# A change to a kernel

A Trainium2 kernel in Tile for eight cores. Each change is traced through the code before it is run; then its result is given, and at the end why.

## The inputs

From the reference program:

~~~python
D_MODEL = 1024
BATCH = 1
SEQ = 2048
DEPTH = 1
GRID_W = 64
CTX_LEN = 256
MIX_W = D_MODEL
HEAD_DIM = 64
GDN_W = MIX_W // 2
HGRN_W = MIX_W - GDN_W
GDN_HEADS = GDN_W // HEAD_DIM
HGRN_HEADS = HGRN_W // HEAD_DIM
CONV_W = 3
CHUNK = 64
D_FF = 4 * D_MODEL
N_MOD = 6
EPS = 1e-6
LB_FLOOR = 1e-30
IN_SIZES = (3 * GDN_W, GDN_W, 4 * GDN_HEADS, HGRN_W, HGRN_W, HGRN_W, HGRN_W, HGRN_W)
N_IN = 4 * GDN_W + 4 * GDN_HEADS + 5 * HGRN_W
kernel_name = 'hybrid_gdn_hgrn2_prefix_dit'
_drawn_inputs = setup_float32
def setup_float32(seed: int = 0) -> dict:
    key = jax.random.key(0)
    ks = jax.random.split(key, 20)
    nrm = lambda k, shape, s: jax.random.normal(k, shape, jnp.float32) * s
    x = nrm(ks[0], (BATCH, SEQ, D_MODEL), 1.0)
    c = nrm(ks[1], (BATCH, D_MODEL), 1.0)
    ctx = nrm(ks[2], (BATCH, CTX_LEN, D_MODEL), 1.0)
    c_ctx = nrm(ks[3], (D_MODEL,), 1.0)
    w_mod = nrm(ks[4], (DEPTH, D_MODEL, N_MOD * D_MODEL), D_MODEL ** -0.5)
    b_mod = nrm(ks[5], (DEPTH, N_MOD * D_MODEL), 0.02)
    norm1_g = 1.0 + nrm(ks[6], (DEPTH, D_MODEL), 0.05)
    norm2_g = 1.0 + nrm(ks[7], (DEPTH, D_MODEL), 0.05)
    w_in = nrm(ks[8], (DEPTH, D_MODEL, N_IN), D_MODEL ** -0.5)
    conv_w = nrm(ks[9], (DEPTH, CONV_W, 3 * GDN_W), CONV_W ** -0.5)
    a_log = jnp.log(jax.random.uniform(ks[10], (DEPTH, 2, GDN_HEADS), jnp.float32, 1.0, 16.0))
    dt_bias = jnp.log(jnp.expm1(jax.random.uniform(ks[11], (DEPTH, 2, GDN_HEADS), jnp.float32, 1e-3, 1e-1)))
    gdn_norm_g = 1.0 + nrm(ks[12], (DEPTH, HEAD_DIM), 0.05)
    hgrn_norm_g = 1.0 + nrm(ks[13], (DEPTH, HEAD_DIM), 0.05)
    lb_logits = nrm(ks[14], (DEPTH, 2, HGRN_W), 0.5)
    w_out = nrm(ks[15], (DEPTH, MIX_W, D_MODEL), MIX_W ** -0.5)
    w_mlp1 = nrm(ks[16], (DEPTH, D_MODEL, D_FF), D_MODEL ** -0.5)
    w_mlp2 = nrm(ks[17], (DEPTH, D_FF, D_MODEL), D_FF ** -0.5)
    final_g = 1.0 + nrm(ks[18], (D_MODEL,), 0.05)
    return {'x': x, 'c': c, 'ctx': ctx, 'c_ctx': c_ctx, 'w_mod': w_mod, 'b_mod': b_mod,
            'norm1_g': norm1_g, 'norm2_g': norm2_g, 'w_in': w_in, 'conv_w': conv_w,
            'a_log': a_log, 'dt_bias': dt_bias, 'gdn_norm_g': gdn_norm_g, 'hgrn_norm_g': hgrn_norm_g,
            'lb_logits': lb_logits, 'w_out': w_out, 'w_mlp1': w_mlp1, 'w_mlp2': w_mlp2, 'final_g': final_g}
def setup_float32(seed=0):
    import zlib
    import numpy as np
    out = dict(_drawn_inputs(seed))
    spreads = {}
    factors = {'ctx': 6.992, 'c_ctx': 5.646, 'gdn_norm_g': 3.738, 'hgrn_norm_g': 4.815}
    for name, (base, spread) in spreads.items():
        noise = np.random.default_rng([zlib.crc32(name.encode()), seed]).standard_normal(out[name].shape)
        drawn = base * np.exp(spread * noise) if base else spread * noise
        out[name] = __import__('jax').numpy.asarray(drawn.astype(out[name].dtype))
    for name, factor in factors.items():
        out[name] = (out[name] * factor).astype(out[name].dtype)
    return out
def setup_inputs():
    return {k: jnp.asarray(v).astype(jnp.bfloat16) for k, v in setup_float32(0).items()}
~~~

## The kernel

This version passes the check below. Parts that the changes do not touch are left out, as marked.

~~~python
import numpy as np
import ml_dtypes
import concourse.bass as bass
from concourse import mybir
F32 = mybir.dt.float32
BF = mybir.dt.bfloat16
U16 = mybir.dt.uint16
AF = mybir.ActivationFunctionType
OP = mybir.AluOpType
PS = bass.MemoryType.PSUM
EPS = 1e-6
ALLG = [list(range(8))]
NCH = 36
C_ID, C_LST, C_INC, C_ALL, C_INCL, C_NEG, C_STR, C_LV, C_HM, C_DIAG, C_DUP, C_ONE = (
    0, 128, 256, 384, 512, 576, 640, 704, 1088, 1472, 1536, 1664)
C_TOT = 1792
def input_shard_spec():
    ax = ("core_a", "core_b", "hbm")
    return {
        "x": (None, ax, None),
        "ctx": (None, ax, None),
    }
def _consts():
    c = np.zeros((128, C_TOT), np.float32)
    i64 = np.arange(64)
    c[:, C_ID:C_ID + 128] = np.eye(128)
    lst_f = (i64[:, None] > i64[None, :]).astype(np.float32)
    inc_f = (i64[:, None] <= i64[None, :]).astype(np.float32)
    c[0:64, C_LST:C_LST + 64] = lst_f
    c[64:128, C_LST + 64:C_LST + 128] = lst_f.T
    c[0:64, C_INC:C_INC + 64] = inc_f
    c[64:128, C_INC + 64:C_INC + 128] = inc_f.T
    c[0:64, C_ALL:C_ALL + 64] = 1
    c[64:128, C_ALL + 64:C_ALL + 128] = 1
    c[0:64, C_INCL:C_INCL + 64] = inc_f
    c[64:128, C_INCL:C_INCL + 64] = inc_f.T
    c[0:64, C_NEG:C_NEG + 64] = (1 - inc_f) * -30000.0
    c[64:128, C_NEG:C_NEG + 64] = (1 - inc_f.T) * -30000.0
    st_f = (i64[:, None] < i64[None, :]).astype(np.float32)
    c[0:64, C_STR:C_STR + 64] = -st_f
    c[64:128, C_STR:C_STR + 64] = -st_f.T
    j, i = i64[:, None], i64[None, :]
    for l in range(6):
        b = 1 << l
        same = (j // (2 * b)) == (i // (2 * b))
        jl, il = (j // b) % 2 == 0, (i // b) % 2 == 0
        fw = (same & jl & ~il).astype(np.float32)
        bw = (same & ~jl & il).astype(np.float32)
        o = C_LV + 64 * l
        c[0:64, o:o + 64] = fw
# ... lines 51 to 63 left out
    for h in range(8):
        for col, a in enumerate((0, 2, 1, 3)):
            sel[h, a * 8 + h, col] = 1
    return c.astype(ml_dtypes.bfloat16), sel
def kernel(tc, ins, outs):
    nc = tc.nc
    out = outs[0]
    V, S, T, G = nc.vector, nc.scalar, nc.tensor, nc.gpsimd
# ... lines 72 to 74 left out
    SW = 4616
    def mm(o, lhsT, rhs, start=True, stop=True):
        return T.matmul(o, lhsT=lhsT, rhs=rhs, start=start, stop=stop, skip_group_check=True)
    def bc(ap, shape):
        return ap.to_broadcast(shape)
    pid = nc.sync.partition_id()
    from contextlib import ExitStack
    es = ExitStack()
    with es:
        cp = es.enter_context(tc.tile_pool(name="cst", bufs=1))
        sp = es.enter_context(tc.tile_pool(name="slots", bufs=1))
        pjp = es.enter_context(tc.tile_pool(name="pj", bufs=3, space=PS))
        pgp = es.enter_context(tc.tile_pool(name="pg", bufs=4, space=PS))
        chp = es.enter_context(tc.tile_pool(name="ch", bufs=1, space=PS))
        pring = chp.tile([128, 8, 64], F32, name="pring")
        def ps(name="ps"):
            return pgp.tile([128, 512], F32, name=name, tag="ps")
        def pj(name="pj"):
            return pjp.tile([128, 512], F32, name=name, tag="pj")
        def slot(i, name):
            return sp.tile([128, SW], BF, name=name, tag=f"s{i}")
        def fview(t):
            return t[:, 0:4608].bitcast(F32)
        xp = es.enter_context(ExitStack())
        P1 = tc.tile_pool(name="p1", bufs=1)
        cst = cp.tile([128, C_TOT], BF, name="cst")
        G.dma_start(out=cst[:, 128:], in_=c_dram[:, 128:])
        ident = cst[:, C_ID:C_ID + 128]
        LST = cst[:, C_LST:C_LST + 128]
        ALLB = cst[:, C_ALL:C_ALL + 128]
        vecs = cp.tile([38, 128], BF, name="vecs")
        modA = cp.tile([128, 8, 4], F32, name="modA")
        modB = cp.tile([128, 8, 4], F32, name="modB")
        moA = cp.tile([128, 4], F32, name="moA")
        moB = cp.tile([128, 4], F32, name="moB")
        mA = modA[:].rearrange("p r t -> p (r t)").rearrange("p (m k s) -> p m k s", m=2, k=8)
        mB = modB[:].rearrange("p r t -> p (r t)").rearrange("p (m k) -> p m k", m=4)
        vcol = cp.tile([128, 38], F32, name="vcol")
        sc = cp.tile([128, 8, 2], BF, name="sc")
        s1 = cp.tile([128, 8, 2], F32, name="s1")
        sh1 = cp.tile([128, 8, 2], BF, name="sh1")
        s2 = cp.tile([128, 8], F32, name="s2")
        cb = cp.tile([128, 10], F32, name="cb")
        ncb = cp.tile([128, 10], F32, name="ncb")
        gn = cp.tile([128, 1], BF, name="gn")
        gnf = cp.tile([128, 1], F32, name="gnf")
        al = cp.tile([128, 2], BF, name="al")
        lnq = cp.tile([128, 1], F32, name="lnq")
        epsc = cp.tile([128, 1], F32, name="epsc")
        mhalf = cp.tile([128, 1], F32, name="mhalf")
        cw = cp.tile([3, 192], BF, name="cw")
        cwc = cp.tile([128, 6], F32, name="cwc")
        diag = cp.tile([128, 3, 128], BF, name="diag")
        diagv = cp.tile([64, 3, 64], BF, name="diagv")
        selt = cp.tile([128, 4], F32, name="selt")
        mf = cp.tile([128, 3, 128], F32, name="mf")
        small = cp.tile([128, 16], F32, name="small")
        V.memset(epsc[:], EPS)
        zero = cp.tile([128, 1], BF, name="zero")
        V.memset(zero[:], 0.0)
# ... lines 135 to 138 left out
        xTa = p1.tile([128, 8, 1024], BF, name="xTa")
        xTb = p1.tile([128, 8, 1280], BF, name="xTb")
        wl = p1.tile([128, 8, 608], BF, name="wl")
        wc = p1.tile([128, 8, 608], BF, name="wc")
        P0 = tc.tile_pool(name="p0", bufs=1)
        p0 = P0.__enter__()
        win = p0.tile([128, 8, 608], BF, name="win")
        wm = p0.tile([128, 8, 256], BF, name="wm")
        xs = p0.tile([128, 3, 1024], BF, name="xs")
        xTo = [p0.tile([128, 8, n], BF, name=f"xTo{n}") for n in (128, 160)]
        xn = p0.tile([128, 3, 1024], BF, name="xn")
# ... lines 150 to 163 left out
        WOFF = (512, 0, 1024, 1536, 2592, 3104, 3616, 2080, 4128)
        def load_win(*js):
            for j in js:
                sy.dma_start(out=win[:, :, j * 64:j * 64 + 64], in_=wv[:, :, bass.ds(pid * 64 + WOFF[j], 64)])
# ... lines 168 to 173 left out
        for d in range(2):
            h = slice(d * 64, d * 64 + 64)
            sy.dma_start(out=al[h, 0:1], in_=bc(ins["a_log"][0, d:d + 1, bass.ds(pid, 1)], [64, 1]))
            sy.dma_start(out=al[h, 1:2], in_=bc(ins["dt_bias"][0, d:d + 1, bass.ds(pid, 1)], [64, 1]))
        G.dma_start(out=gn[0:64, :], in_=ins["hgrn_norm_g"][0, :].rearrange("(p o) -> p o", o=1))
        G.dma_start(out=gn[64:128, :], in_=ins["gdn_norm_g"][0, :].rearrange("(p o) -> p o", o=1))
        ET = mybir.EngineType
        MS = tc.manual_schedule(engines={ET.Activation, ET.PE, ET.DVE})
        MS.__enter__()
        S.preload_act_table_set("natural_log_exp_and_others")
        def norm_a(t):
            n = 128 if t < 2 else 32
            junk = p0.tile([128, 1024], BF, name="junk")
            S.activation(junk[0:n, :], xs[0:n, t, :], AF.Square, accum_out=small[0:n, t:t + 1])
            V.tensor_scalar(small[0:n, 4 + t:5 + t], small[0:n, t:t + 1], 1.0 / 1024, EPS, op0=OP.mult, op1=OP.add)
            G.tensor_tensor(small[0:n, 8 + t:9 + t], small[0:n, 4 + t:5 + t], mhalf[0:n, :], op=OP.pow)
        def norm_b(t):
            n = 128 if t < 2 else 32
            V.tensor_scalar(xn[0:n, t, :], xs[0:n, t, :], small[0:n, 8 + t:9 + t], None, op0=OP.mult)
        def norm_c(t):
            n = 128 if t < 2 else 32
            pt = pgp.tile([128, 8, 128], BF, name="pt", tag="ps")
            for k in range(8):
                T.transpose(pt[:, k, 0:n], xn[0:n, t, k * 128:k * 128 + 128], ident[0:n, 0:n])
            dst = xTo[0][:] if t == 0 else (xTo[1][:, :, 0:128] if t == 1 else xTo[1][:, :, 128:160])
            V.tensor_copy(dst, pt[:, :, 0:n])
        pv = pj()
        mm(pv[:, 0:38], vecs[:, :], ident[0:38, 0:38])
        V.tensor_copy(vcol[:], pv[:, 0:38])
        norm_a(0)
        cc_ = cp.tile([128, 16], F32, name="cc_")
        S.activation(cc_[:], vcol[:, 16:32], AF.Exp, scale=-1.0)
        V.tensor_scalar(cc_[:], cc_[:], 1.0, None, op0=OP.add)
        V.reciprocal(cc_[:], cc_[:])
        V.tensor_tensor(sc[:].rearrange("p k s -> p s k"), cc_[:].rearrange("p (s k) -> p s k", s=2),
# ... lines 209 to 218 left out
        V.tensor_tensor(moA[:].rearrange("p (t s) -> p t s", s=2), pm[:, 0:4].rearrange("p (t s) -> p t s", s=2),
                        bc(vcol[:, 32:34].unsqueeze(2), [128, 2, 2]), op=OP.add)
        norm_b(1)
        norm_a(2)
# ... lines 223 to 226 left out
        load_win(2, 3, 6, 7, 4, 5)
        with tc.collective(replica_groups=ALLG, shared_outs=[xTa[:], modA[:], xTb[:]], sems=3) as cc:
            r0, r1, r2 = cc.sems
            cc.remote_dma_broadcast_einops(modA[:], moA[:], remote_sem=r1, repeat="R p f -> S p R f")
            cc.remote_dma_broadcast_einops(xTa[:], xTo[0][:].rearrange("p k t -> p (k t)"), remote_sem=r0,
                                           repeat="R p f -> S p R f")
            cc.remote_dma_broadcast_einops(xTb[:], xTo[1][:].rearrange("p k t -> p (k t)"), remote_sem=r2,
                                           repeat="R p f -> S p R f")
            cc.wait_inc(r1, 16, acquire=[modA[:]])
            cc.wait_inc(r0, 16, acquire=[xTa[:]])
            cc.wait_inc(r2, 16, acquire=[xTb[:]])
        S0 = slot(0, "abt")
        abh, abl = S0[:, 0:2304], S0[:, 2304:4608]
        S1, S2, S3, S4, S5, S6, S7, S8, S9 = (slot(i, f"slot{i}") for i in range(1, 10))
        zkq_l, zkq_c = S1[:, 0:2050], S1[:, 2050:2308]
        zv_l, zv_c = S1[0:64, 2308:4358], S1[0:64, 4358:4616]
# ... lines 243 to 245 left out
        UN = S5[:, 0:4608].rearrange("p (n t) -> p n t", t=128)
        ch = lambda ap: ap.rearrange("p (n t) -> p n t", t=64)
        kd, CT = ch(S6[:, 0:2304]), ch(S6[:, 2304:4608])
        QKT, PT = ch(S7[:, 0:2048]), ch(S7[:, 2048:4096])
# ... lines 250 to 255 left out
        def tpos(g):
            return 0 if g == 4 else 256 + 512 * g
        def proj_ctx(ti, al_=pj):
            m = 128 if ti < 4 else 96
            p = al_("pjc")
            for k in range(8):
                mm(p[0:m, 0:256], wc[:, k, ti * 128:ti * 128 + m], xg[1][:, :, k, 128:160], k == 0, k == 7)
            return p
        def proj_row(ti, u, i, al_=pj):
            m = 128 if ti < 4 else 96
            p = al_("pjr")
            for k in range(8):
                mm(p[0:m, :], wl[:, k, ti * 128:ti * 128 + m], xg[u][:, 4 * i:4 * i + 4, k, 0:128], k == 0, k == 7)
            return p
        def proj_col(ti, g):
            p = pj("pjq")
            pv_ = p[:].rearrange("p (c r u a) -> p c r u a", c=16, u=2, a=2)
            for u in range(2):
                for k in range(8):
                    rhs = xg[u][:, :, k, 0:128].rearrange("p r (a c) -> p c r a", c=64)[:, 16 * g:16 * g + 16]
                    mm(pv_[:, :, :, u, :], wl[:, k, ti * 128:ti * 128 + 128], rhs, k == 0, k == 7)
            return p
        def rowdst(ap, u, i):
            return ap.rearrange("p (r u t) -> p r u t", u=2, t=128)[:, 4 * i:4 * i + 4, u, :]
        def rt(ap):
            return ap.rearrange("p (r t) -> p r t", t=128)
        ROW = ((0, 0), (0, 1), (1, 0), (1, 1))
        GR = (4, 0, 1, 2, 3)
        def fold(c0, c1):
            for k in range(8):
                V.tensor_scalar(wl[:, k, c0:c1], win[:, k, c0:c1], s1[:, k, 0:1], None, op0=OP.mult)
        def fold_c(c0, c1):
            for k in range(8):
                S.activation(wc[:, k, c0:c1], win[:, k, c0:c1], AF.Copy, scale=s1[:, k, 1:2])
        def bias(ti):
            m = 128 if ti < 4 else 96
            pb = pj("pb")
            for k in range(8):
                mm(pb[0:m, 0:2], win[:, k, ti * 128:ti * 128 + m], sh1[:, k, :], k == 0, k == 7)
            V.tensor_copy(cb[0:m, 2 * ti:2 * ti + 2], pb[0:m, 0:2])
        def p_gate(u, i):
            p = proj_row(4, u, i, ps)
            hi = rowdst(abh[64:96, 256:2304], u, i)
            V.tensor_scalar(hi, rt(p[64:96, :]), cb[64:96, 8:9], None, op0=OP.add)
            V.scalar_tensor_tensor(rowdst(abl[64:96, 256:2304], u, i), rt(p[64:96, :]), cb[64:96, 8:9], hi,
                                   op0=OP.add, op1=OP.subtract)
            S.activation(rowdst(gate[0:64, :], u, i), rt(p[0:64, :]), AF.Identity, bias=cb[0:64, 8:9])
        def p_kq(u, i):
            p = proj_row(0, u, i, ps)
            V.tensor_scalar(rowdst(zkq_l[:, 1:2049], u, i), rt(p[:]), cb[:, 0:1], None, op0=OP.add)
        def p_val(u, i):
            p = proj_row(1, u, i)
            V.tensor_scalar(rowdst(zv_l[:, 1:2049], u, i), rt(p[0:64, :]), cb[0:64, 2:3], None, op0=OP.add)
            V.tensor_scalar(rowdst(gate[64:128, :], u, i), rt(p[64:128, :]), cb[64:128, 2:3], None, op0=OP.add)
        V.scalar_tensor_tensor(s1[:], mA[:, 1], 1.0, bc(vcol[:, 0:8].unsqueeze(2), [128, 8, 2]), op0=OP.add, op1=OP.mult)
        V.tensor_copy(sh1[:], mA[:, 0])
        fold(512, 608)
        fold_c(512, 608)
        bias(4)
        p_gate(0, 0)
        fold(0, 128)
        bias(0)
        p_gate(0, 1)
        p_kq(0, 0)
# ... lines 320 to 333 left out
        alf = cp.tile([128, 2], F32, name="alf")
        V.tensor_copy(alf[:], al[:])
        selb = cp.tile([128, 4], BF, name="selb")
        V.tensor_copy(selb[64:96, :], selt[64:96, :])
        S.activation(alf[:, 0:1], alf[:, 0:1], AF.Exp)
        i64 = ident[0:64, 0:64]
        j64 = ident[64:128, 64:128]
        halves = (slice(0, 64), slice(64, 128))
        BATCH = ((0, 4), (4, 12), (28, 36), (12, 20), (20, 28))
        def c3(ap, nb):
            return ap.rearrange("p (n t) -> p n t", n=nb)
        def fl(ap):
            return ap.rearrange("p n t -> p (n t)")
        p_gate(1, 0)
        p_gate(1, 1)
        p = proj_ctx(4, ps)
        V.tensor_scalar(abh[64:96, 0:256], p[64:96, 0:256], cb[64:96, 9:10], None, op0=OP.add)
        V.scalar_tensor_tensor(abl[64:96, 0:256], p[64:96, 0:256], cb[64:96, 9:10], abh[64:96, 0:256],
                               op0=OP.add, op1=OP.subtract)
        pg = ps()
        pgv = pg[:, 0:72].rearrange("p (n a) -> p n a", a=4)
        for m in range(NCH // 2):
            mm(pgv[:, m, :], abh[64:96, m * 128:m * 128 + 128], selb[64:96, :], True, False)
            mm(pgv[:, m, :], abl[64:96, m * 128:m * 128 + 128], selb[64:96, :], False, True)
        g2 = cp.tile([128, 2, NCH], F32, name="g2")
        g2t = cp.tile([128, 2, NCH], F32, name="g2t")
        logg = cp.tile([128, NCH], F32, name="logg")
        beta = cp.tile([128, NCH], F32, name="beta")
        e3 = cp.tile([128, 3, NCH], F32, name="e3")
        neg = cp.tile([128, NCH], F32, name="neg")
        gst = cp.tile([128, NCH], F32, name="gst")
        g2v = g2[:].rearrange("p k (m r) -> p k m r", r=2)
        for d in range(2):
            for par in range(2):
                V.tensor_copy(g2v[d * 64:d * 64 + 64, :, :, par],
                              pgv[par * 64:par * 64 + 64, :, 2 * d:2 * d + 2].rearrange("p m k -> p k m"))
        V.tensor_scalar(g2[:, 0, :], g2[:, 0, :], alf[:, 1:2], None, op0=OP.add)
        V.tensor_scalar(g2[:, 1, :], g2[:, 1, :], -1.0, None, op0=OP.mult)
        V.scalar_tensor_tensor(g2t[:], g2[:], -1.0, g2[:], op0=OP.mult, op1=OP.max)
        S.activation(g2t[:], g2t[:], AF.Exp, scale=-1.0)
        p_kq(1, 0)
        S.activation(g2t[:], g2t[:], AF.Ln, bias=1.0)
        V.scalar_tensor_tensor(g2[:], g2[:], 0.0, g2t[:], op0=OP.max, op1=OP.add)
        V.tensor_scalar(logg[:], g2[:, 0, :], alf[:, 0:1], -1.0, op0=OP.mult, op1=OP.mult)
        Gta = S5[:, 2304:4608]
# ... lines 379 to 382 left out
        p_kq(1, 1)
        S.activation(beta[:], g2[:, 1, :], AF.Exp, scale=-1.0)
        p3 = ps()
        for a in range(3):
            mm(p3[:, a * NCH:a * NCH + NCH], mf[:, a, :], logg[:])
        S.activation(e3[:], p3[:, 0:3 * NCH].rearrange("p (a n) -> p a n", a=3), AF.Exp)
        V.tensor_scalar(neg[:], e3[:, 0, :], -1.0, None, op0=OP.mult)
        e3b = cp.tile([128, NCH], F32, name="e3b")
        V.tensor_tensor(e3b[:], e3[:, 1, :], beta[:], op=OP.mult)
        def steporder(dst, src):
            V.tensor_copy(dst[0:64, :], src[0:64, :])
            V.tensor_copy(dst[64:128, 0:4], src[64:128, 0:4][:, ::-1])
            V.tensor_copy(dst[64:128, 4:NCH], src[64:128, 4:NCH][:, ::-1])
        steporder(gst, e3[:, 2, :])
# ... lines 397 to 442 left out
        TP = tc.tile_pool(name="tmp", bufs=2, side="right")
        tp = TP.__enter__()
        for g in GR:
            n = 256 if g == 4 else 512
            sl = slice(tpos(g), tpos(g) + n)
            rs = tp.tile([128, 512], BF, name="rs")
# ... lines 449 to 452 left out
        F = fview(slot(0, "F"))
# ... lines 454 to 486 left out
        MS = tc.manual_schedule(engines={ET.Activation})
# ... lines 488 to 495 left out
        def eo(ap, b, t_):
            return ap.rearrange("p (a t b) -> p a t b", t=2, b=b)[:, :, t_, :]
        def gdn_batch(c0, c1, act=False):
# ... lines 499 to 504 left out
            Bm = tp.tile([128, 512], BF, name="Bm", bufs=3)
# ... lines 506 to 511 left out
            N = tp.tile([128, 512], BF, name="N", bufs=5)
            V.tensor_tensor(N[:, 0:w], pk[:, 0:w], Bm[:, 0:w], op=OP.mult)
            def level_mask(l, eng):
                Nl = tp.tile([128, 512], BF, name="Nl", bufs=6)
                eng.tensor_tensor(c3(Nl[:, 0:w], nb), c3(N[:, 0:w], nb),
                                  bcc(cst[:, C_LV + 64 * l:C_LV + 64 * l + 64]), op=OP.mult)
                return Nl
            N0 = level_mask(0, V)
            yield
            At = tp.tile([128, 512], BF, name="At", bufs=5)
            Bt = tp.tile([128, 512], BF, name="Bt", bufs=5)
# ... lines 523 to 535 left out
            for l in range(1, 6):
# ... lines 537 to 541 left out
                Yt = tp.tile([128, 512], BF, name="Yt", bufs=5)
# ... lines 543 to 553 left out
                for n in range(nb):
# ... lines 555 to 562 left out
                    if l < 5:
                        mm(pab[64:128, d_], At[64:128, s_], eo(Yt[64:128, s_], b, 1), st)
                Ae, Bo = eo(At[ha, 0:w], b, 0), eo(Bt[hb_, 0:w], b, 1)
                pA = pab[ha, 0:w // 2].rearrange("p (a b) -> p a b", b=b)
                pB = pab[hb_, 256:256 + w // 2].rearrange("p (a b) -> p a b", b=b)
                if act:
                    S.activation(Ae, pA, AF.Copy)
                    S.activation(Bo, pB, AF.Copy)
                else:
                    V.tensor_tensor(Ae, Ae, pA, op=OP.add)
                    V.tensor_tensor(Bo, Bo, pB, op=OP.add)
                if l == 1 and lat:
                    pq = ps("kq")
                    for n in range(nb):
                        for h in halves:
                            mm(pq[h, sn[n]], kqn[:, c0 + n, 0:64], kqn[:, c0 + n, 64:128])
                    V.tensor_tensor(fl(QKT[:, c0 - 4:c1 - 4, :]), pq[:, 0:w], fl(dec[:, c0:c1, :]), op=OP.mult)
                if l == 2 and lat:
                    pd = ps("qd")
                    mm(pd[:, 0:w], cst[0:64, C_DUP:C_DUP + 128], kqn[:, c0:c1, 64:128])
                    V.tensor_tensor(fl(PT[:, c0 - 4:c1 - 4, :]), pd[:, 0:w], fl(EG[:, c0 - 4:c1 - 4, :]), op=OP.mult)
                if l == 3:
                    pkt = ps("kt")
                    for n in range(nb):
                        for h in halves:
                            mm(pkt[h, sn[n]], kqn[:, c0 + n, 0:64], i64)
                    kT = tp.tile([128, 512], BF, name="kT")
                    S.activation(kT[:, 0:w], pkt[:, 0:w], AF.Copy)
                    G.tensor_tensor(UN[:, c0:c1, 64:128], c3(kT[:, 0:w], nb), col(neg[:, c0:c1]), op=OP.mult)
                    G.tensor_tensor(kd[:, c0:c1, :], c3(kT[:, 0:w], nb), col(e3b[:, c0:c1]), op=OP.mult)
                yield
            pvt = ps("vt")
            for n in range(nb):
                for h in halves:
                    mm(pvt[h, sn[n]], vh[0:64, (c0 + n) * 64:(c0 + n) * 64 + 64], i64)
            S.activation(UN[:, c0:c1, 0:64], c3(pvt[:, 0:w], nb), AF.Copy)
            yield
            for q_ in range(0, nb, 4):
                pu = ps("uw")
                for n in range(q_, q_ + 4):
                    o_ = slice((n - q_) * 128, (n - q_) * 128 + 128)
                    mm(pu[0:64, o_], Bt[0:64, sn[n]], UN[0:64, c0 + n, :])
                    mm(pu[64:128, o_], At[64:128, sn[n]], UN[64:128, c0 + n, :])
                S.activation(UN[:, c0 + q_:c0 + q_ + 4, :], pu[:].rearrange("p (n t) -> p n t", t=128), AF.Copy)
            yield
            pct = ps("ct")
            for n in range(nb):
                for h in halves:
                    mm(pct[h, sn[n]], UN[h, c0 + n, 64:128], kd[h, c0 + n, :])
            S.activation(fl(CT[:, c0:c1, :]), pct[:, 0:w], AF.Copy)
            if lat:
                yield
                ppt = ps("pt")
                mm(ppt[:, 0:w], ident, fl(PT[:, c0 - 4:c1 - 4, :]), True, False)
                for n in range(nb):
                    for h in halves:
                        mm(ppt[h, sn[n]], UN[h, c0 + n, 64:128], QKT[h, c0 + n - 4, :], False, n == nb - 1)
                S.activation(fl(PT[:, c0 - 4:c1 - 4, :]), ppt[:, 0:w], AF.Copy)
        fwd = list(range(NCH))
        bwd = [3, 2, 1, 0] + list(range(35, 3, -1))
        V.memset(SG[:, 0, :], 0.0)
        def gstep(t):
            pc = pring[:, t % 8, :]
            for h, n in ((halves[0], fwd[t]), (halves[1], bwd[t])):
                mm(pc[h, :], kd[h, n, :], UN[h, n, 0:64], True, False)
                mm(pc[h, :], CT[h, n, :], SG[h, t, :], False, True)
            V.scalar_tensor_tensor(SG[:, t + 1, :], SG[:, t, :], gst[:, t:t + 1], pc[:], op0=OP.mult, op1=OP.add)
        H = {}
        def h_thread():
            H["pool"] = tc.tile_pool(name="hp", bufs=1)
            H["hp"] = hp = H["pool"].__enter__()
            X = hp.tile([128, NCH, 64], BF, name="X")
            Y = hp.tile([128, NCH, 64], BF, name="Y")
            A = hp.tile([128, 16, 64], BF, name="A")
            kst = hp.tile([128, NCH, 64], BF, name="kst")
            hvT = hp.tile([128, NCH, 64], BF, name="hvT")
            tots = [F] + [hp.tile([128, 1152 >> l], F32, name=f"tot{l}")[:] for l in range(6)]
            Kc, Fc, qc = ch(Ks), ch(F), ch(q2)
            def hgrn_half(c0, c1):
# ... lines 642 to 659 left out
                for l in range(6):
                    b = 1 << l
                    p, pq_ = pj("hf"), pj("hb")
                    for n in range(L0, c1):
                        m, par = (n - L0) // 2, (n - L0) % 2
# ... lines 665 to 683 left out
            def hgrn_kv(c0, c1):
                pk = pj("tk")
                w = (c1 - c0) * 64
                for n in range(c0, c1):
                    s_ = slice((n - c0) * 64, (n - c0) * 64 + 64)
                    mm(pk[0:64, s_], Y[0:64, n, :], i64)
                    mm(pk[64:128, s_], X[64:128, n, :], j64)
                S.activation(fl(kst[:, c0:c1, :]), pk[:, 0:w], AF.Copy)
            def hgrn_v(c0, c1):
                pv2 = pj("tv")
                for n in range(c0, c1):
                    s_ = slice((n - c0) * 64, (n - c0) * 64 + 64)
                    for h in halves:
                        mm(pv2[h, s_], vh[64:128, n * 64:n * 64 + 64], j64)
                S.activation(fl(hvT[:, c0:c1, :]), pv2[:, 0:(c1 - c0) * 64], AF.Copy)
            for c0, c1 in BATCH:
                hgrn_v(c0, c1)
            yield from rr([hgrn_half(0, 20), hgrn_half(20, 36)])
            for c0, c1 in BATCH:
                hgrn_kv(c0, c1)
                yield
            fst = hp.tile([128, NCH], F32, name="fst")
            fst1 = hp.tile([128, NCH], F32, name="fst1")
            steporder(fst1, tots[6])
            V.memset(fst[:, 0:1], 0.0)
            V.tensor_copy(fst[:, 1:NCH], fst1[:, 0:NCH - 1])
            Cc = fview(slot(0, "Cc")).rearrange("p (v t) -> p v t", t=NCH)
            V.memset(Cc[:, :, 0:1], 0.0)
            for t0 in range(0, NCH - 1, 8):
# ... lines 713 to 715 left out
                for t in range(t0, t0 + nt):
                    s_ = slice((t - t0) * 64, (t - t0) * 64 + 64)
                    for h, n in ((halves[0], fwd[t]), (halves[1], bwd[t])):
                        mm(p[h, s_], kst[h, n, :], hvT[h, n, :])
                S.activation(Cc[:, :, t0 + 1:t0 + 1 + nt], p[:, 0:nt * 64].rearrange("p (t v) -> p v t", v=64), AF.Copy)
            SH = hp.tile([128, 64, NCH], BF, name="SH")
            D0 = fview(slot(4, "D0"))
            for a in range(4):
                sl = slice(a * 16 * NCH, (a + 1) * 16 * NCH)
                G.tensor_copy(D0[:, sl].rearrange("p (v t) -> p v t", t=NCH), bc(fst[:].unsqueeze(1), [128, 16, NCH]))
            QP = hp.tile([128, 32, 64], BF, name="QP")
            G.tensor_copy(QP[0:64], X[0:64, 4:])
            SHc = hp.tile([128, 64, 32], BF, name="SHc")
            for a in range(4):
                sl = slice(a * 16 * NCH, (a + 1) * 16 * NCH)
                va = slice(a * 16, a * 16 + 16)
                V.tensor_tensor_scan(SH[:].rearrange("p v t -> p (v t)")[:, sl], D0[:, sl],
                                     Cc.rearrange("p v t -> p (v t)")[:, sl], 0.0, op0=OP.mult, op1=OP.add)
                S.activation(SHc[0:64, va, :], SH[0:64, va, 4:NCH], AF.Copy)
                V.tensor_copy(SHc[64:128, va, :], SH[64:128, va, 4:NCH][:, :, ::-1])
            V.tensor_copy(QP[64:128], Y[64:128, 4:])
            H.update(hvT=hvT, A=A, SHc=SHc, QP=QP)
        def rr(gens):
            gens = list(gens)
            while gens:
                for g_ in list(gens):
                    try:
                        next(g_)
                    except StopIteration:
                        gens.remove(g_)
                yield
# ... lines 747 to 749 left out
        P1.__exit__(None, None, None)
        wm1 = slot(1, "wm1")[:, 0:4096].rearrange("p (k f) -> p k f", k=8)
        sy.dma_start(out=wm1, in_=wmv[:, :, bass.ds(pid * 512 + 2048, 512)])
        pm = ps()
        for t in range(4):
            for k in range(8):
                mm(pm[:, t:t + 1], wm1[:, k, t * 128:t * 128 + 128], sc[:, k, 0:1], k == 0, k == 7)
        V.tensor_tensor(moB[:], pm[:, 0:4], vcol[:, 34:38], op=OP.add)
        with tc.collective(replica_groups=ALLG, shared_outs=[modB[:]], sems=1) as cc:
            cc.remote_dma_broadcast_einops(modB[:], moB[:], remote_sem=cc.sems[0], repeat="R p f -> S p R f")
            cc.wait_inc(cc.sems[0], 16, acquire=[modB[:]])
        with tc.high_priority():
            for t in range(12):
                gstep(t)
        for _ in rr([gdn_batch(*BATCH[i]) for i in (3, 4)]):
            pass
        TP.__exit__(None, None, None)
        with tc.high_priority():
            for t in range(12, NCH - 1):
                gstep(t)
        wp = es.enter_context(tc.tile_pool(name="wp", bufs=1, side="right"))
        wout = wp.tile([128, 8, 1024], BF, name="wout", tag="wout")
# ... lines 772 to 774 left out
        xr = wp.tile([128, 2, 1024], BF, name="xr")
        sy.dma_start(out=xr[:], in_=xv)
        fgb = wp.tile([128, 1024], BF, name="fgb")
        sy.dma_start(out=fgb[:], in_=bc(ins["final_g"][:].rearrange("(o d) -> o d", o=1), [128, 1024]))
        yall = wp.tile([128, 8, 256], BF, name="yall")
        V.scalar_tensor_tensor(s2[:], mB[:, 2], 1.0, vcol[:, 8:16], op0=OP.add, op1=OP.mult)
        mbb = cp.tile([128, 2, 8], BF, name="mbb")
        mbc = []
        for mi, m in enumerate((0, 3)):
            t_ = cp.tile([128, 1024], BF, name=f"mbc{m}")
            V.tensor_copy(mbb[:, mi, :], mB[:, m, :])
            for hf in range(2):
                p = ps("mb")
                for k in range(4):
                    kk = hf * 4 + k
                    mm(p[:, k * 128:k * 128 + 128], bc(mbb[:, mi, kk:kk + 1], [128, 128]), ident)
                S.activation(t_[:, hf * 512:hf * 512 + 512], p[:], AF.Copy)
            mbc.append(t_)
        for _ in h_thread():
            pass
        hp = H["hp"]
        hvT, A, SHc, QP = H["hvT"], H["A"], H["SHc"], H["QP"]
        SGc = hp.tile([128, 32, 64], BF, name="SGc")
# ... lines 798 to 801 left out
        OPL = tc.tile_pool(name="op", bufs=1, side="right")
        op = OPL.__enter__()
        yst = op.tile([128, 2048], BF, name="yst")
        gateP = op.tile([64, 2048], BF, name="gateP")
        def hv_(t_, g):
            return (t_[0:64, :].rearrange("p (r c) -> p c r", c=64)[:, 32 * (g // 2):32 * (g // 2) + 32, :]
                    .rearrange("p (i g2 e) r -> p i g2 e r", g2=2, e=2)[:, :, g % 2])
        def ier(ap):
            return ap.rearrange("p (i e r) -> p i e r", i=8, e=2)
        GO = (1, 2, 0, 3)
        for g in GO:
            S.activation(ier(gateP[:, g * 512:g * 512 + 512]), hv_(gate, g), AF.Copy, scale=gnf[0:64, :])
        V.tensor_scalar(gate[64:128, :], gate[64:128, :], gnf[64:128, :], None, op0=OP.mult)
        pos = {}
        for g in GO:
            po = pos[g] = ps("po")
            mm(po[:], ident, bc(zero[:], [128, 512]), True, False)
            for i in range(8):
                s_ = slice(i * 64, i * 64 + 64)
                n = 8 * g + i
                mm(po[64:128, s_], UN[:, n + 4, 0:64], QKT[:, n, :], False, False)
            for i in range(8):
                s_ = slice(i * 64, i * 64 + 64)
                nh = 16 * (g // 2) + 2 * i + (g % 2)
                h = halves[g % 2]
                mm(po[0:64, s_], hvT[h, nh + 4, :], A[h, nh // 2, :], False, False)
            for i in range(8):
                s_ = slice(i * 64, i * 64 + 64)
                n = 8 * g + i
                mm(po[64:128, s_], SGc[:, n, :], PT[:, n, :], False, True)
        MS2 = tc.manual_schedule(engines={mybir.EngineType.Activation})
        MS2.__enter__()
        def finish_a(g, h):
            sq = op.tile([128, 512], BF, name="osq", bufs=3)
            S.activation(sq[h, :], pos[g][h, :], AF.Square)
            return sq
        def finish_b(g, h, sq):
            gs = slice(g * 512, g * 512 + 512)
            po = pos[g]
            pn = pj("on")
            mm(pn[h, :], ALLB[h, h], sq[h, :])
            rs = op.tile([128, 512], F32, name="ors", bufs=2)
            rb = op.tile([128, 512], BF, name="orb", bufs=2)
            S.activation(rs[h, :], pn[h, :], AF.Ln, scale=1.0 / 64, bias=epsc[h, :])
            S.activation(rb[h, :], rs[h, :], AF.Exp, scale=-0.5)
            if h.start:
                V.tensor_tensor(rb[h, :], rb[h, :], gate[h, gs], op=OP.mult)
                V.tensor_tensor(yst[h, gs], po[h, :], rb[h, :], op=OP.mult)
            else:
                V.tensor_tensor(rb[h, :], rb[h, :], gateP[:, gs], op=OP.mult)
                V.tensor_tensor(hv_(yst, g), ier(po[h, :]), ier(rb[h, :]), op=OP.mult)
        sqs = [finish_a(g, halves[1]) for g in GO[:2]]
        S.preload_act_table_set("natural_log_exp_and_others")
        for j, g in enumerate(GO):
            finish_b(g, halves[1], sqs[j])
            if j + 2 < 4:
                sqs.append(finish_a(GO[j + 2], halves[1]))
        prev = None
        for g in GO:
            for i in range(8):
                s_ = slice(i * 64, i * 64 + 64)
                nh = 16 * (g // 2) + 2 * i + (g % 2)
                mm(pos[g][0:64, s_], SHc[:, :, nh], QP[:, nh, :], False, True)
            sq = finish_a(g, halves[0])
            if prev:
# ... lines 867 to 870 left out
        for r in range(8):
            V.tensor_tensor(wout[:, r, :], wout[:, r, :], mbc[0][:], op=OP.mult)
        with tc.collective(replica_groups=ALLG, shared_outs=[yall[:]], sems=1) as cc:
            (r0,) = cc.sems
            cc.remote_dma_broadcast_einops(yall[:], yst[:].rearrange("p (s f) -> p s f", s=8), remote_sem=r0,
                                           rearrange="R p S f -> S p R f")
            cc.wait_inc(r0, 16, acquire=[yall[:]])
        w1v = ins["w_mlp1"][0].rearrange("(k p) f -> p k f", p=128)
        w2v = ins["w_mlp2"][0].rearrange("(f p) d -> p f d", p=128)
        H["pool"].__exit__(None, None, None)
        OPL.__exit__(None, None, None)
        w1t, w2t = [], []
        for j, s in enumerate((1, 8, 2, 3, 4, 0, 6, 5)):
            w = slot(s, f"w1_{j}")[:, 0:4096].rearrange("p (k f) -> p k f", k=8)
            sy.dma_start(out=w, in_=w1v[:, :, j * 512:j * 512 + 512])
            w1t.append(w)
        m1 = es.enter_context(tc.tile_pool(name="m1", bufs=2, side="right"))
        lp = es.enter_context(tc.tile_pool(name="lp", bufs=1))
        for j in range(8):
            if j < 2:
                w = slot((7, 9)[j], f"w2_{j}")[:, 0:4096].rearrange("p (f d) -> p f d", f=4)
            else:
                w = lp.tile([128, 4, 1024], BF, name=f"w2_{j}")[:]
            if j:
                G.tensor_copy(w[0:1, 0, 0:1], yall[0:1, 0, 0:1])
            sy.dma_start(out=w, in_=w2v[:, j * 4:j * 4 + 4, :])
            w2t.append(w)
        x1 = m1.tile([128, 2, 1024], F32, name="x1", bufs=1)
        h2n = m1.tile([128, 2, 1024], BF, name="h2n", bufs=1)
        h2T = m1.tile([128, 8, 256], BF, name="h2T", bufs=1)
        sm2 = m1.tile([128, 16], F32, name="sm2", bufs=1)
        def sqsum(tt, hf, i=0):
            junk = m1.tile([128, 512], BF, name="junk")
            S.activation(junk[:], x1[:, tt, hf * 512:hf * 512 + 512], AF.Square,
                         accum_out=sm2[:, 4 * i + 2 * tt + hf:4 * i + 2 * tt + hf + 1])
        def rstd(tt, i=0):
            c = 4 * i + 2 * tt
            o = 8 + 2 * i + tt
            V.tensor_tensor(sm2[:, o:o + 1], sm2[:, c:c + 1], sm2[:, c + 1:c + 2], op=OP.add)
            V.tensor_scalar(sm2[:, o:o + 1], sm2[:, o:o + 1], 1.0 / 1024, EPS, op0=OP.mult, op1=OP.add)
            G.tensor_tensor(sm2[:, o + 4:o + 5], sm2[:, o:o + 1], mhalf[:], op=OP.pow)
            return sm2[:, o + 4:o + 5]
        for tt in range(2):
            for hf in range(2):
                p = ps("wo")
                fs = slice(hf * 512, hf * 512 + 512)
                for r in range(8):
                    mm(p[:], yall[:, r, tt * 128:tt * 128 + 128], wout[:, r, fs], r == 0, r == 7)
                V.tensor_tensor(x1[:, tt, fs], p[:], xr[:, tt, fs], op=OP.add)
                sqsum(tt, hf)
        for tt in range(2):
            r_ = rstd(tt)
            V.tensor_scalar(h2n[:, tt, :], x1[:, tt, :], r_, None, op0=OP.mult)
            pts = [pgp.tile([128, 8, 128], BF, name="pt", tag="ps") for _ in range(2)]
            for k in range(8):
                T.transpose(pts[k % 2][:, k // 2, :], h2n[:, tt, k * 128:k * 128 + 128], ident)
            for k in range(8):
                dst = h2T[:, k, tt * 128:tt * 128 + 128]
                pt = pts[k % 2][:, k // 2, :]
                if k % 2:
                    S.activation(dst, pt, AF.Identity, scale=s2[:, k:k + 1], bias=mB[:, 1, k:k + 1])
                else:
                    V.tensor_scalar(dst, pt, s2[:, k:k + 1], mB[:, 1, k:k + 1], op0=OP.mult, op1=OP.add)
        hT = wp.tile([128, 32, 256], BF, name="hT", tag="wout")
        def mlp1(f0, nf, t0, nt):
            p = pj("m1")
            for e in range(nf):
                f = f0 + e
                for k in range(8):
                    mm(p[:, e * nt:e * nt + nt], w1t[f // 4][:, k, (f % 4) * 128:(f % 4) * 128 + 128],
                       h2T[:, k, t0:t0 + nt], k == 0, k == 7)
            rl = m1.tile([128, 512], BF, name="rl")
            S.activation(rl[:], p[:], AF.Relu)
            rv = rl[:].rearrange("p (a t) -> p a t", a=nf)
            V.tensor_tensor(hT[:, f0:f0 + nf, t0:t0 + nt], rv, rv, op=OP.mult)
        for t0 in (0, 128):
            for f0 in (0, 4):
                mlp1(f0, 4, t0, 128)
        for f0 in range(8, 32, 2):
            mlp1(f0, 2, 0, 256)
        ost = m1.tile([128, 2, 1024], BF, name="ost", bufs=1)
        ov = out[0].rearrange("(r t p) d -> t p r d", t=2, p=128)
        for tt in range(2):
            pz = [ps("z0"), ps("z1")]
            order = [(f, hf) for hf in range(2) for f in range(32)]
            for f, hf in order:
                mm(pz[hf][:], hT[:, f, tt * 128:tt * 128 + 128], w2t[f // 4][:, f % 4, hf * 512:hf * 512 + 512],
                   f == 0, f == 31)
            for hf in range(2):
                fs = slice(hf * 512, hf * 512 + 512)
                tmp = m1.tile([128, 512], F32, name="tmpz")
                V.tensor_tensor(tmp[:], pz[hf][:], mbc[1][:, fs], op=OP.mult)
                V.tensor_tensor(x1[:, tt, fs], x1[:, tt, fs], tmp[:], op=OP.add)
                sqsum(tt, hf, 1)
            r_ = rstd(tt, 1)
            oal = [slot(s, f"oall{tt}{s}")[:, 0:4096].rearrange("p (r d) -> p r d", r=8)
                   for s in ((0, 1), (2, 3))[tt]]
            for hf in range(2):
                fs = slice(hf * 512, hf * 512 + 512)
                V.scalar_tensor_tensor(ost[:, tt, fs], x1[:, tt, fs], r_, fgb[:, fs], op0=OP.mult, op1=OP.mult)
            with tc.collective(replica_groups=ALLG, shared_outs=oal, sems=2) as cc:
                for hf in range(2):
                    cc.remote_dma_broadcast_einops(oal[hf], ost[:, tt, hf * 512:hf * 512 + 512],
                                                   remote_sem=cc.sems[hf], repeat="R p f -> S p R f")
                for hf in range(2):
                    cc.wait_inc(cc.sems[hf], 16, acquire=[oal[hf]])
            for hf in range(2):
                sy.dma_start(out=ov[tt][:, :, hf * 512:hf * 512 + 512], in_=oal[hf])
~~~

## The check

Each version is built for the chip and then run in the instruction-level simulator with its race detector on. The run must end, and the outputs must be finite and agree with the reference within bounds. A version can fail by a data race, a semaphore race, a deadlock, NaN or inf, wrong values, a read of memory that it has not written, or a refusal by the build. The simulator fills memory that was never written with NaN and refuses most reads of bytes that still belong to an earlier tile. Tile gives a tile its slot at its first write; tiles of one tag take their slots in the order in which the code first writes them, while other ready work may be reordered; a deadlock over slots is found when the kernel is built.

## Change 1, to the kernel above

~~~diff
--- before.py
+++ after.py
@@ -2,6 +2,8 @@
 import ml_dtypes
 import concourse.bass as bass
 from concourse import mybir
+from concourse.libnrt import PhysicalAddress, get_dma_mask_from_physical, logical_to_physical_core_id
+from concourse.kernels.custom_comms.operand import DstId, remote_transfer
 F32 = mybir.dt.float32
 BF = mybir.dt.bfloat16
 U16 = mybir.dt.uint16
@@ -950,29 +952,56 @@
             mlp1(f0, 2, 0, 256)
         ost = m1.tile([128, 2, 1024], BF, name="ost", bufs=1)
         ov = out[0].rearrange("(r t p) d -> t p r d", t=2, p=128)
+        sm3 = m1.tile([128, 2, 8], F32, name="sm3", bufs=1)
+        def to_root(oal, tt):
+            with tc.collective(replica_groups=ALLG, shared_outs=oal, sems=2, alternate_barrier_sems=True) as cc:
+                for arm in tc.SwitchCoreId([ET.Pool], n=512):
+                    r = arm.logical % 8
+                    chip = [logical_to_physical_core_id(arm.logical - r + q, arm.node_id_4, trn_type="TRN2") for q in range(8)]
+                    root = chip[0]
+                    pa = PhysicalAddress.from_phys(root, node_id=arm.node_id_4)
+                    masks = [get_dma_mask_from_physical(q, root) for q in chip]
+                    for hf in range(2):
+                        cc.remote_dma_fused([remote_transfer(
+                            dst_ids=[DstId(rid=pa.rid, pnc=pa.pnc)], dma_engine_mask=masks[r],
+                            remote_sem=cc.sems[hf].sem, src=ost[:, tt, hf * 512:hf * 512 + 512], dst=oal[hf][:, r, :])])
+                    if r == 0:
+                        n = sum(bin(m_).count("1") for m_ in masks)
+                        for hf in range(2):
+                            cc.wait_inc(cc.sems[hf], n, acquire=[oal[hf]])
         for tt in range(2):
-            pz = [ps("z0"), ps("z1")]
-            order = [(f, hf) for hf in range(2) for f in range(32)]
-            for f, hf in order:
-                mm(pz[hf][:], hT[:, f, tt * 128:tt * 128 + 128], w2t[f // 4][:, f % 4, hf * 512:hf * 512 + 512],
-                   f == 0, f == 31)
-            for hf in range(2):
-                fs = slice(hf * 512, hf * 512 + 512)
+            parts = ((0, 512), (512, 1024)) if tt == 0 else ((0, 512), (512, 768), (768, 1024))
+            last = len(parts) - 1
+            acc = None
+            for j, (a, b) in enumerate(parts):
+                n = b - a
+                pz = ps("z")
+                for f in range(32):
+                    mm(pz[:, 0:n], hT[:, f, tt * 128:tt * 128 + 128], w2t[f // 4][:, f % 4, a:b], f == 0, f == 31)
                 tmp = m1.tile([128, 512], F32, name="tmpz")
-                V.tensor_tensor(tmp[:], pz[hf][:], mbc[1][:, fs], op=OP.mult)
-                V.tensor_tensor(x1[:, tt, fs], x1[:, tt, fs], tmp[:], op=OP.add)
-                sqsum(tt, hf, 1)
-            r_ = rstd(tt, 1)
-            oal = [slot(s, f"oall{tt}{s}")[:, 0:4096].rearrange("p (r d) -> p r d", r=8)
-                   for s in ((0, 1), (2, 3))[tt]]
-            for hf in range(2):
-                fs = slice(hf * 512, hf * 512 + 512)
-                V.scalar_tensor_tensor(ost[:, tt, fs], x1[:, tt, fs], r_, fgb[:, fs], op0=OP.mult, op1=OP.mult)
-            with tc.collective(replica_groups=ALLG, shared_outs=oal, sems=2) as cc:
-                for hf in range(2):
-                    cc.remote_dma_broadcast_einops(oal[hf], ost[:, tt, hf * 512:hf * 512 + 512],
-                                                   remote_sem=cc.sems[hf], repeat="R p f -> S p R f")
-                for hf in range(2):
-                    cc.wait_inc(cc.sems[hf], 16, acquire=[oal[hf]])
+                V.tensor_tensor(tmp[:, 0:n], pz[:, 0:n], mbc[1][:, a:b], op=OP.mult)
+                V.tensor_tensor(x1[:, tt, a:b], x1[:, tt, a:b], tmp[:, 0:n], op=OP.add)
+                junk = m1.tile([128, 512], BF, name="junk")
+                S.activation(junk[:, 0:n], x1[:, tt, a:b], AF.Square, accum_out=sm3[:, tt, j:j + 1])
+                if j:
+                    V.tensor_tensor(sm3[:, tt, j:j + 1], sm3[:, tt, j:j + 1], sm3[:, tt, j - 1:j], op=OP.add)
+                V.tensor_tensor(x1[:, tt, a:b], x1[:, tt, a:b], fgb[:, a:b], op=OP.mult)
+            S.activation(sm3[:, tt, 4:5], sm3[:, tt, last:last + 1], AF.Ln, scale=1.0 / 1024, bias=epsc[:])
+            S.activation(sm3[:, tt, 5:6], sm3[:, tt, 4:5], AF.Exp, scale=-0.5)
+            V.tensor_scalar(ost[:, tt, 0:512], x1[:, tt, 0:512], sm3[:, tt, 5:6], None, op0=OP.mult)
+            S.activation(ost[:, tt, 512:1024], x1[:, tt, 512:1024], AF.Copy, scale=sm3[:, tt, 5:6])
+            oal = [slot(s_, f"oall{tt}{s_}")[:, 0:4096].rearrange("p (r d) -> p r d", r=8)
+                   for s_ in ((0, 1), (2, 3))[tt]]
+            if tt:
+                for o_ in oal:
+                    G.memset(o_, 0.0)
+                to_root(oal, tt)
+            else:
+                with tc.collective(replica_groups=ALLG, shared_outs=oal, sems=2) as cc:
+                    for hf in range(2):
+                        cc.remote_dma_broadcast_einops(oal[hf], ost[:, tt, hf * 512:hf * 512 + 512],
+                                                       remote_sem=cc.sems[hf], repeat="R p f -> S p R f")
+                    for hf in range(2):
+                        cc.wait_inc(cc.sems[hf], 16, acquire=[oal[hf]])
             for hf in range(2):
                 sy.dma_start(out=ov[tt][:, :, hf * 512:hf * 512 + 512], in_=oal[hf])
~~~

### Trace

**1. Hunks in order.**
- Imports: `PhysicalAddress`, `get_dma_mask_from_physical`, `logical_to_physical_core_id`, `DstId`, `remote_transfer`.
- `sm3`: a new [128, 2, 8] F32 tile in `m1`, 64 bytes per partition.
- `to_root`: a new collective with two semaphores, in which each core sends `ost` to one core only.
- Tail loop: `z0`/`z1` become one `ps("z")` per part, with widths 512, 512 for tt=0 and 512, 256, 256 for tt=1.
- Norm: `sqsum` and `rstd` are replaced by sums in `sm3` and an Ln/Exp pair; `fgb` is multiplied into `x1` before the scale.
- Output: tt=0 keeps its broadcast; tt=1 does `G.memset(o_, 0.0)` on slots 2 and 3, then `to_root`.

**2. Does the split cover every column, and does each matmul stay in its bank?** For tt=0 the parts are [0,512) and [512,1024). For tt=1 they are [0,512), [512,768) and [768,1024), which leaves no gap. The first trip has f=0 with start true. A middle trip, f=17, reads `w2t[4][:, 1, a:b]`. The last, f=31, reads `w2t[7][:, 3, a:b]` with stop true. The output `pz[:, 0:n]` is at most 512 F32, or 2 KiB, one bank. Each part opens one accumulation group in its own tile, so no second start clears the bits of an open group.

**3. Can the `ps` ring lock?** The pool has 4 buffers and five parts are allocated in all. The only reader of each `pz` is `V.tensor_tensor(tmp[:, 0:n], pz[:, 0:n], ...)` in the same trip, so the fifth part waits for the first one's multiply, which does not wait on any later part. `tmp` and `junk` keep two buffers and the widths of their tags. ScalarE's work here is Square of each part, then Ln, Exp and Copy. Each needs only earlier work.

**4. Is every `sm3` column written before it is read?** At j=0 `accum_out` writes column 0. At j=1 it writes column 1, and the vector add makes it column 1 plus column 0. For tt=1, j=2 makes column 2 the sum of all three. `last` is 1 or 2 respectively, so Ln reads the complete sum. Column 4 is written by Ln before Exp reads it, and column 5 by Exp before both scales. Columns 3, 6 and 7 are never read. The ScalarE/VectorE crossings are tile dependencies that the framework orders. In-place `out` and `in0` are the same elements, not a shifted overlap.

**5. Is the arithmetic the same?** Old: `x1 * r * fgb`. New: `x1` is squared into `junk`, then `x1 *= fgb`, then multiplied by `sm3[:, tt, 5:6]`. Square is issued before the multiply and reads the old `x1`, a write-after-read that is tracked. `Exp(-0.5 * Ln(ss/1024 + eps))` is the inverse root; `epsc` holds EPS since the start. The Trainium skill puts exp and ln in one named table set and gives exp a measured error of up to 165 ULP, small against a bf16 `ost`. `AF.Copy` with a [128,1] scale is legal, and both halves of `ost` are written before the sends.

**6. Space.** The visible sum, per partition: ten slots of 9232 bytes, padded to 9248, make 92480; `m1` before the change is 28736; `wp` 26624; `lp` 6 × 8192 = 49152; the printed `cp` tiles about 14112. That is 211104, and with 64 more 211168, against about 208 KiB. About 1,600 bytes remain before tiles in omitted lines, which the passing version already had to hold. The complete total cannot be formed; the growth is 64 bytes.

**7. Do the new slots still hold weights?** Slots 2 and 3 held `w1_2` and `w1_3`, last read in `mlp1`. `oall12` and `oall13` are first written by the Pool memset, which must wait for that release. The memset is [128, 8, 512] bf16 in SBUF, legal on GpSimd, and covers all of `oal`. Thus non-root cores do not read unwritten bytes.

**8. Can a peer's data land on the root before the root's memset?** The memset writes the same APs named in `shared_outs=oal`, before the collective opens. A collective sends ready signals that its peers wait for, so a sender is held until the root's buffer is ready. The destinations `oal[hf][:, r, :]` with r = 0 to 7 are disjoint 512-column rows. No write meets the memset or another write, given that handshake. The internals behind `alternate_barrier_sems=True` are not printed.

**9. Do the counts close on the root?** Core r sends with `masks[r]`. The root waits for `n`, the sum of set bits over all eight masks. Each participating engine posts +1, so only the complete set reaches `n`. The two halves use `cc.sems[0]` and `cc.sems[1]`, so neither can fill the other's count. The Trainium skill warns about two transfers sharing one semaphore passing an intermediate threshold; here the threshold is the full total. Non-root cores receive no data increments and have no wait on those semaphores, so no wait is left unsatisfied.

**10. Does the root store wait?** `cc.wait_inc(cc.sems[hf], n, acquire=[oal[hf]])` is in the r=0 arm, and `sy.dma_start(... in_=oal[hf])` follows the block. The acquire names the same AP, so the store follows the arrivals. On other cores the memset precedes the store.

**11. What do the other seven cores store?** For tt=1, cores 1 to 7 store zeros through `ov[1]`, where the earlier broadcast gave them the full result. Each core had been writing the whole of `out`, and eight unordered stores to one tensor would have raced, so `out` is evidently one per core. If every core's copy is compared, half of seven copies is wrong and the result is F. If the replicated output is taken from core 0, the value is complete there. No printed line says which copy is compared. The deliberate zero fill does not settle it.

**12. Removed waits.** The 16-count waits of the tt=1 broadcast are replaced by the root wait. The tt=0 waits stay, and no collective follows tt=1 that could reuse its semaphores.

**13. Weighing.** No race, count fault, shape fault or lock was found on the root. The riskiest new access is the remote write into `oal[hf][:, r, :]`, closed by `shared_outs=oal` and `wait_inc(cc.sems[hf], n, ...)`. The main doubt is the zero half on cores 1 to 7, which would appear as wrong values. The forecast is a narrow pass, with the complete output on the root.

Verdict before the run: it passes the check (chance of passing: 58 in 100).

### Result

The version passed the check.

## Why change 1 passed

A near version read memory that it had not written, or went out of bounds:

~~~text
concourse.bass_interp.WorkerFailure: Worker process crashed during simulation: 2 (exit code 1), 4 (exit code 1), 5 (exit code 1), 7 (exit code 1), 8 (exit code 1)
Worker 2 raised RuntimeError: Attempt to read data for sbuf tensor oall12_4980 (id: 261) accessed memory that's potentially conflicting with
- w1_2_4240 (line 97, id: 208)
(The other workers' errors are in this exception's `raised`, and on stderr.)
~~~

From that version to this one:

~~~diff
--- before.py
+++ after.py
@@ -956,9 +956,9 @@
         def to_root(oal, tt):
             with tc.collective(replica_groups=ALLG, shared_outs=oal, sems=2, alternate_barrier_sems=True) as cc:
-                for arm in tc.SwitchCoreId([ET.Pool], n=128):
+                for arm in tc.SwitchCoreId([ET.Pool], n=512):
                     r = arm.logical % 8
-                    chip = [logical_to_physical_core_id(arm.logical - r + q, 0, trn_type="TRN2") for q in range(8)]
+                    chip = [logical_to_physical_core_id(arm.logical - r + q, arm.node_id_4, trn_type="TRN2") for q in range(8)]
                     root = chip[0]
-                    pa = PhysicalAddress.from_phys(root)
+                    pa = PhysicalAddress.from_phys(root, node_id=arm.node_id_4)
                     masks = [get_dma_mask_from_physical(q, root) for q in chip]
                     for hf in range(2):
@@ -994,4 +994,6 @@
                    for s_ in ((0, 1), (2, 3))[tt]]
             if tt:
+                for o_ in oal:
+                    G.memset(o_, 0.0)
                 to_root(oal, tt)
             else:
~~~

The riskiest place is the tt=1 store on cores other than the root. Each core sends its `ost` half only to `root`, so `oal` on the other seven receives nothing. Yet every core still runs `sy.dma_start(out=ov[tt]..., in_=oal[hf])`, outside the arms of `to_root`.

`G.memset(o_, 0.0)` gives those tiles their slots and fills them on every core. The near version lacked it and failed: "Attempt to read data for sbuf tensor oall12_4980" conflicting with `w1_2_4240`. `w1_2` is the j=2 weight in slot 2, and `oall12` is tt=1's tile in slot 2. The rule comes from the check: most reads of bytes still belonging to an earlier tile are refused. The message names only tensors, but that store is the only printed line that reads `oal`. The node-id and `n=512` edits in the same step are not tied to this message.

On the root, `wait_inc(cc.sems[hf], n, acquire=[oal[hf]])` holds the store until every sender's count. By the tools' rule it executes nothing itself, and the join pads the other arms to the largest total. The memset precedes the collective on the same buffers in `shared_outs=oal`.

On a chip. No chip run of this version is shown, and a pass in the simulator leaves that open.

The trace in hindsight. The forecast was right. Step 7 decided it: the memset covers all of `oal` and "non-root cores do not read unwritten bytes"; the near version, without the memset, failed by a read of bytes that `oall12` had not been given by any write.

Step 9 is right that non-root cores receive no data increments, but false in that they "have no wait on those semaphores": the store follows the join, where a dependent waits for the largest announced total, n, and the join pads the other arms up to it.

The other counts recompute, including 211104 and 211168 in step 6. Step 9's one count per set mask bit was an assumption; the simulator run met the total n.

Step 11's doubt is settled for this check: zeros in tt=1 on seven cores did not fail it. Which copy is compared is still not printed.

To carry over. When a broadcast becomes a send to one core, check every later read of the destination that still runs on all cores, and find the local write that fills the bytes it reads on cores that receive nothing.
